# A change to a kernel

A Trainium2 kernel in Tile. Each change is traced through the code before it is run; then its result is given, and at the end why.

## The inputs

From the reference program:

~~~python
D_MODEL = 1024
BATCH = 1
SEQ = 128
DEPTH = 2
DEC_BATCH = 1
DEC_SEQ = 512
PAST_LEN = 128
GRID_W = 64
D_MIX = D_MODEL
MIX_W = D_MIX // 4
CHUNK = 128
EPS = 1e-6
SSD_HEAD_DIM = 64
SSD_HEADS = MIX_W // SSD_HEAD_DIM
SSD_GROUPS = 2
SSD_STATE = 64
SSD_CONV = 4
SSD_XBC = MIX_W + 2 * SSD_GROUPS * SSD_STATE
SSD_COLS = MIX_W + SSD_XBC + 2 * SSD_HEADS
RET_HEADS = 4
RET_HEAD_DIM = MIX_W // RET_HEADS
ROPE_BASE = 10000.0
RET_COLS = 4 * MIX_W
S5_GROUP_CH = 16
S5_GROUPS = MIX_W // S5_GROUP_CH
S5_STATE = 64
S5_COLS = MIX_W
LRU_BLOCKS = 4
LRU_BLOCK = MIX_W // LRU_BLOCKS
LRU_CONV = 4
LRU_C = 8.0
LRU_COLS = 2 * MIX_W
IN_COLS = SSD_COLS + RET_COLS + S5_COLS + LRU_COLS
D_FF = ((8 * D_MODEL // 3 + 127) // 128) * 128
FFN_CONV = 3
kernel_name = 'hybrid_diffusion_parallel_ssm_step'
_first_inputs = setup_inputs
_narrow_inputs = setup_inputs
~~~

The reference program's inputs, by name, type and shape:

~~~text
x_prompt: float32 [1, 128, 1024]
x_sample: float32 [1, 512, 1024]
state_ssd: float32 [1, 2, 2, 4, 64, 64]
state_ret: float32 [1, 2, 2, 4, 64, 64]
state_s5: float32 [1, 2, 2, 16, 64, 2]
state_lru: float32 [1, 2, 2, 256]
c: float32 [1, 1024]
c_ctx: float32 [1024]
norm1_w: float32 [2, 1024]
norm2_w: float32 [2, 1024]
mod_w: float32 [2, 1024, 6144]
mod_b: float32 [2, 6144]
w_in: float32 [2, 1024, 2568]
ssd_conv_w: float32 [2, 4, 512]
ssd_conv_b: float32 [2, 512]
ssd_dt_bias: float32 [2, 2, 4]
ssd_a_log: float32 [2, 2, 4]
ssd_d: float32 [2, 4]
ssd_norm_w: float32 [2, 256]
ret_gn_w: float32 [2, 256]
s5_lam_re: float32 [2, 2, 16, 64]
s5_lam_im: float32 [2, 2, 16, 64]
s5_log_step: float32 [2, 2, 16]
s5_b_re: float32 [2, 16, 64, 16]
s5_b_im: float32 [2, 16, 64, 16]
s5_c_re: float32 [2, 16, 16, 64]
s5_c_im: float32 [2, 16, 16, 64]
s5_d: float32 [2, 256]
s5_glu_w: float32 [2, 256, 512]
lru_conv_w: float32 [2, 4, 256]
lru_conv_b: float32 [2, 256]
lru_wa: float32 [2, 2, 4, 64, 64]
lru_ba: float32 [2, 2, 4, 64]
lru_wx: float32 [2, 2, 4, 64, 64]
lru_bx: float32 [2, 2, 4, 64]
lru_lambda: float32 [2, 2, 256]
w_out: float32 [2, 1024, 1024]
ffn_w_up: float32 [2, 1024, 5632]
ffn_conv_w: float32 [2, 3, 2816]
ffn_conv_b: float32 [2, 2816]
ffn_w_down: float32 [2, 2816, 1024]
final_norm_w: float32 [1024]
~~~

## The kernel

This version passes the check below. Parts that the changes do not touch are left out, as marked.

~~~python
from contextlib import ExitStack
import numpy as np
import concourse.bass as bass
import concourse.tile as tile
from concourse import mybir
from concourse._compat import with_exitstack
F32 = mybir.dt.float32
F32R = mybir.dt.float32r
I32 = mybir.dt.int32
AF = mybir.ActivationFunctionType
ALU = mybir.AluOpType
PSUM = bass.MemoryType.PSUM
DRAM = bass.MemoryType.DRAM
P = 128
NT = 640
PGW = 648
P0, S0 = 2, 133
EPS = 1e-6
L = 2
HALF = ((0, 320), (320, 320))
# ... lines 21 to 24 left out
TB = 161
RAWS, SPLITS = 4, 5
# ... lines 27 to 48 left out
def hybrid_kernel(ctx: ExitStack, tc: tile.TileContext, I, O, dbg=None):
    nc = tc.nc
    fresh, last = {}, {}
    sec = ["start"]
# ... lines 53 to 71 left out
    V, G, A, T, SP = Eng(nc.vector), Eng(nc.gpsimd), Eng(nc.scalar), Eng(nc.tensor), Eng(nc.sync)
# ... lines 73 to 77 left out
    smp = pool("sm")
# ... lines 79 to 83 left out
    def page(tag, dt=F32, name="pg"):
        t = pgp.tile([P, PGW], dt, tag=tag, name=name, bufs=PAGES[tag])
        fresh[t.tensor.name] = tag
        return t
    def paged(tag, shape, name, dt=F32):
        n = int(np.prod(shape))
        t = page(tag, dt, name)[:, :n]
        if len(shape) == 1:
            return t
        names = "abcd"[:len(shape)]
        return t.rearrange(f"p ({' '.join(names)}) -> p {' '.join(names)}", **dict(zip(names[1:], shape[1:])))
    def bank(tag):
        t = psp.tile([P, 512], F32, tag=tag, name=tag, bufs=BANKS[tag])
        fresh[t.tensor.name] = tag
        return t
    def r2f(ap):
        return ap.bitcast(F32)
    ct = cst.tile([P, NCST], F32, name="ct")
    SP.dma_start(ct, I["cst"])
    def C(name):
        o, w = CST[name]
        return ct[:, o:o + w]
# ... lines 106 to 116 left out
    idn = C("idn")
    def pr(l, name, i=0, n=None):
        o, w = PAR[name]
        return par[l][:, o + i:o + (w if n is None else i + n)]
# ... lines 121 to 128 left out
    def wsplit(ap, n, cut=512):
        out = []
        for c0 in range(0, n, cut):
            w = min(cut, n - c0)
            raw = wp.tile([P, 512], F32, tag="raw", name="raw", bufs=RAWS)
            SP.dma_start(raw[:, :w], ap[:, c0:c0 + w])
            hi = wp.tile([P, 512], F32R, tag="hi", name="hi", bufs=SPLITS)
            lo = wp.tile([P, 512], F32R, tag="lo", name="lo", bufs=SPLITS)
            A.copy(hi[:, :w], raw[:, :w])
            lo_i[0] += 1
            lo_eng[lo_i[0] % len(lo_eng)].tensor_tensor(lo[:, :w], raw[:, :w], r2f(hi[:, :w]), op=ALU.subtract)
            out.append((c0, c0 + w, hi, lo))
        return out
    def split(src, hi, lo, eng=None):
        A.copy(hi, src)
        (eng or G).tensor_tensor(lo, src, r2f(hi), op=ALU.subtract)
    def mm3(ps, wh, wl, mh, ml, first, last):
        T.matmul(ps, wh, mh, start=first, stop=False)
        T.matmul(ps, wh, ml, start=False, stop=False)
        T.matmul(ps, wl, mh, start=False, stop=last)
    def col_tile(w, act, nk=8, width=128, halves=(0, 1), col=None):
        col = col or (lambda k: k * width)
        old = sec[0]
        sec[0] = old + "*"
        out = [bank("mm") for _ in halves]
        for c0, c1, hi, lo in w:
            ks = [k for k in range(nk) if c0 <= col(k) < c1]
            for ps, h in zip(out, halves):
                o, n = HALF[h]
                for k in ks:
                    c = slice(col(k) - c0, col(k) - c0 + width)
                    mm3(ps[:width, :n], hi[:, c], lo[:, c], act[k][0][:, o:o + n], act[k][1][:, o:o + n],
                        k == 0, k == nk - 1)
        sec[0] = old
        return out
# ... lines 164 to 174 left out
    def mod_units(l, c):
        ps = bank("mod")
        for k in range(8):
            for i in range(2):
                raw = wp.tile([P, 512], F32, tag="raw", name="raw", bufs=RAWS)
# ... lines 180 to 187 left out
        tl = smp.tile([64, 16, 2], F32, tag="modtl", name="modtl")
        V.tensor_copy(tl, tt[64:128, :, 0:2])
        V.tensor_tensor(tl, tl, tt[0:64, :, 0:2], op=ALU.add)
        dst = modT[l][c]
        for j in range(2):
            src = tl[32 * j:32 * j + 32].rearrange("p (q b) c -> p q b c", b=4)
# ... lines 194 to 201 left out
    def filler(n=1):
        old = sec[0]
        sec[0] = "mod"
# ... lines 205 to 210 left out
        sec[0] = old
# ... lines 212 to 222 left out
        A.activation(q, ms, AF.Abs_reciprocal_sqrt, bias=c_eps)
        V.scalar_tensor_tensor(p, ms, EPS, q, op0=ALU.add, op1=ALU.mult)
        V.tensor_tensor(p, p, q, op=ALU.mult)
        V.scalar_tensor_tensor(out, p, -3.0, q, op0=ALU.add, op1=ALU.mult)
    class Norm:
# ... lines 228 to 230 left out
        def add(self, k, h):
# ... lines 232 to 236 left out
            sq = page("Y", name="nsq")[:, :n]
# ... lines 238 to 245 left out
        def apply(self, l, i, h, hh):
            am, sh = amul[l][i], modT[l][3 * i]
            o, n = HALF[h]
            for k in range(8):
                t = chp.tile([P, 320], F32, tag="nt", name="nt")
                hi, lo = [v[:, o:o + n] for v in hh[k]]
# ... lines 252 to 255 left out
                for a, w, c in CSEG[h]:
                    w = slice(a, a + w)
                    A.activation(hi[:, w], t[:, w], AF.Identity, bias=sh[:, k, c:c + 1])
                for a, w, c in CSEG[h]:
                    w = slice(a, a + w)
                    if k % 2:
                        A.activation(t[:, w], t[:, w], AF.Identity, bias=sh[:, k, c:c + 1])
                    else:
                        V.scalar_tensor_tensor(lo[:, w], t[:, w], sh[:, k, c:c + 1], r2f(hi[:, w]),
                                               op0=ALU.add, op1=ALU.subtract)
                if k % 2:
                    G.tensor_tensor(lo, t[:, :n], r2f(hi), op=ALU.subtract)
    def h_pages():
        return [(page("H", F32R, "hhi"), page("H", F32R, "hlo")) for _ in range(8)]
    def residual(m, h, ps, gate):
        o, n = HALF[h]
        for a, w, c in CSEG[h]:
            xs = x[m][:, o + a:o + a + w]
            V.scalar_tensor_tensor(xs, ps[:, a:a + w], gate[:, m, c:c + 1], xs, op0=ALU.mult, op1=ALU.add)
# ... lines 275 to 278 left out
    EVP = 400
    def evac(pss, pg, rows=P):
        with tc.high_priority(EVP):
            for h in range(2):
                o, n = HALF[h]
                A.copy(pg[:rows, o:o + n], pss[h][:rows, :n])
    def evac_padded(pss, pg):
        zero_pads(pg)
        with tc.high_priority(EVP):
# ... lines 288 to 299 stand in the diff
    cnt = [0]
    def sm(shape, dt=F32):
        cnt[0] += 1
        n = int(np.prod(shape))
        t = smp.tile([P, n], dt, tag=f"s16_{cnt[0] % 22}" if n <= 16 else f"s40_{cnt[0] % 12}", name="s")
        return t if len(shape) == 1 else t.rearrange("p (a b) -> p a b", b=shape[1])
    def s_tt(a, b, op, out=None):
        out = sm(a.shape[1:]) if out is None else out
        V.tensor_tensor(out, a, b, op=op)
# ... lines 309 to 318 left out
        V.scalar_tensor_tensor(out, a, s, b, op0=op0, op1=op1)
        return out
    M_, A_, S_ = ALU.mult, ALU.add, ALU.subtract
    MAGIC = 12582912.0
    def s_exp(xin, out=None):
        xc = s_ts(xin, 88.0, ALU.min, -87.0, ALU.max)
        k = s_ts(xc, 1.4426950408889634, M_, MAGIC, A_)
        s_ts(k, MAGIC, S_, out=k)
        r = s_stt(k, -0.693359375, xc, M_, A_, out=xc)
# ... lines 328 to 333 left out
        return s_tt(p, e.bitcast(F32), M_, out=out)
# ... lines 335 to 343 left out
        return s_ts(p, 2.0, M_, out=out)
# ... lines 345 to 349 left out
        return s_stt(y, 0.0, lg, ALU.max, A_, out=out)
    def s_sincos(th):
        k = s_ts(th, 0.6366197723675814, M_, MAGIC, A_)
        s_ts(k, MAGIC, S_, out=k)
# ... lines 354 to 364 left out
        cs = s_ts(p, 1.0, A_)
        f = s_ts(k, 0.25, M_, -0.375, A_)
        s_ts(f, MAGIC, A_, out=f)
        s_ts(f, MAGIC, S_, out=f)
# ... lines 369 to 385 left out
        s_tt(t1, t2, A_ if conj else S_, out=o[0])
# ... lines 387 to 392 left out
    for l in range(L):
        s5d.append((drm.tile([8, P, 512], F32, name=f"wb{l}"), drm.tile([8, P, 640], F32, name=f"wc{l}"),
# ... lines 395 to 398 left out
    def s5_prep(l):
        wb, wc, tb = s5d[l]
        def keep(name, shape):
            return smp.tile([P] + shape, F32, tag=f"k_{name}", name=name)
        step = keep("step", [16])
# ... lines 404 to 406 left out
        s_exp(s_tt(lre, step, M_), out=mag)
        cs, sn = s_sincos(s_tt(lim, step, M_))
# ... lines 409 to 420 left out
        s_tt(m2, m2, M_, out=s5m4[l])
# ... lines 422 to 430 left out
        s_tt(t1, rden, M_, out=cf[0])
        t1 = s_tt(s_tt(a[1][1], lre, M_), s_tt(nr, lim, M_), S_)
        s_tt(t1, rden, M_, out=cf[1])
        ap = (keep("apr", [16, 4]), keep("api", [16, 4]))
        cw = (keep("cwr", [16, 4]), keep("cwi", [16, 4]))
        for p in range(4):
            for d in range(2):
                j = 3 - p if d == 0 else p
                dst = [ap[i][:, 8 * d:8 * d + 8, j] for i in range(2)]
# ... lines 440 to 463 left out
        for d in range(2):
            for q in range(2):
# ... lines 466 to 482 left out
                for i in range(2):
                    V.tensor_copy(s5ph[l][:, i, o:o + 4], tab[i][:, :, 32])
                    dst = tb[4 * q:4 * q + 4, :, d, i, :].rearrange("q p c -> p q c")
# ... lines 486 to 491 left out
        for q in range(2):
# ... lines 493 to 501 left out
            ks = []
# ... lines 503 to 560 left out
            for i in range(4):
                for j in range(4):
                    dst = tt[32 * i:32 * i + 32, :, 32 * j:32 * j + 32]
# ... lines 564 to 572 left out
    def s5_mixer(l, hh, y):
# ... lines 574 to 578 left out
        tiles = first_tiles([I["w_in"][l, 4 + i] for i in range(2)], hh)
        for i in range(2):
# ... lines 581 to 587 left out
            for t0, n in ((0, 1), (1, 4)):
# ... lines 589 to 591 left out
                c0 = 33 * t0
# ... lines 593 to 596 left out
        def scans(g):
            q, pq = g // 4, g % 4
            u_ = uq[q][:, pq, :]
            wbt, tbt = page("B", name="wb"), page("B", name="tb")
            SP.dma_start(wbt[:, 0:512], wb[g])
            SP.dma_start(tbt[:, 0:644], tb[g].rearrange("p d i c -> p (d i c)"))
            tbv = tbt[:, 0:644].rearrange("p (d i c) -> p d i c", d=2, i=2)
            out = []
            for d in range(2):
                o = 8 * d + g
                ps = bank("b")
                mov = u_ if d == 0 else u_[:, ::-1]
                for i in range(2):
                    T.matmul(ps[:, TB * i:TB * i + TB], wbt[:, 256 * d + 128 * i:256 * d + 128 * i + 128], mov,
                             start=True, stop=True)
                pv = ps[:, 0:2 * TB].rearrange("p (i c) -> p i c", i=2)
                cb = tbv[:, d, 0:1, :].to_broadcast([P, 2, TB])
                sb = tbv[:, d, 1:2, :].to_broadcast([P, 2, TB])
                ta, rr = page("B", name="s5a"), page("B", name="s5r")
                tav = ta[:, 0:324].rearrange("p (i c) -> p i c", i=2)
                tb_ = ta[:, 324:646].rearrange("p (i c) -> p i c", i=2)
                s = 33 if d == 0 else 129
                V.tensor_tensor(tav[:, :, 1:162], pv, cb, op=M_)
                V.tensor_tensor(tb_, pv[:, ::-1, :], sb, op=M_)
                V.tensor_tensor(tav[:, 0, 1:162], tav[:, 0, 1:162], tb_[:, 0], op=A_)
                V.tensor_tensor(tav[:, 1, 1:162], tav[:, 1, 1:162], tb_[:, 1], op=S_)
                V.tensor_copy(tav[:, :, 0:s + 1:s], s5x0[l][:, :, o, :])
                rv = rr[:, 0:324].rearrange("p (i c) -> p i c", i=2)
                for i in range(2):
                    for a, b in ((0, s), (s, 162)):
                        V.tensor_tensor_scan(rv[:, i, a:b], s5m4[l][:, o:o + 1].to_broadcast([P, b - a]), tav[:, i, a:b],
                                             0.0, op0=M_, op1=A_)
                xa = rr[:, 324:646].rearrange("p (i c) -> p i c", i=2)
# ... lines 630 to 636 stand in the diff
            return out
        ytok = [None]
        def outs(g, xv):
            q, pq = g // 4, g % 4
            if pq == 0:
                ytok[0] = paged("B", [5, 128], "s5yt")
            yk = ytok[0]
            wct = page("B", name="wc")
            SP.dma_start(wct[:, 0:640], wc[g])
            ps = bank("b")
            T.matmul(ps[:, :TB], wct[:, 512:640], uq[q][:, pq, :], start=True, stop=False)
            for d in range(2):
                for i in range(2):
                    mov = xv[d][:, i, :] if d == 0 else xv[d][:, i, ::-1]
                    T.matmul(ps[:, :TB], wct[:, 256 * d + 128 * i:256 * d + 128 * i + 128], mov,
# ... lines 652 to 654 left out
            if pq == 3:
                yt.append(page("B", name="s5y"))
                for t0, n in ((0, 1), (1, 4)):
                    ps = bank("b")
                    for t in range(n):
                        T.transpose(ps[:, 128 * t:128 * t + 128], yk[:, t0 + t, :], idn)
                    A.copy(yt[q][:, 128 * t0:128 * (t0 + n)].rearrange("p (t c j) -> p t j c", j=4, c=32),
# ... lines 662 to 690 left out
    def lru_mixer(l, hh, y):
# ... lines 692 to 696 left out
        V.tensor_scalar(kk, kk, 2.0, None, op0=M_)
# ... lines 698 to 704 left out
        hs = []
        for i in range(2):
            yield
            pss = col_tile(wsplit(I["w_in"][l, i], 1024), hh)
            raw = page("A", name="lraw")
# ... lines 710 to 713 left out
            for d in range(2):
                o = 2 * d + i
                gt = []
                for ax in range(2):
                    t = page("A", name="lg")
                    for h in range(2):
                        ps = bank("a")
                        T.matmul(ps[:, 0:322], gw[d][:, ax, i, :], xr[:, 2 + 322 * h:324 + 322 * h], start=True, stop=True)
                        A.activation(t[:, 2 + 322 * h:324 + 322 * h], ps[:, 0:322], AF.Tanh, scale=0.5,
                                     bias=hb[:, 4 * ax + o:4 * ax + o + 1])
                    gt.append(t)
                tr, ti = gt[0][:, 2:2 + n], gt[1][:, 2:2 + n]
                th = page("A", name="lT")[:, 2:2 + n]
                A.activation(th, tr, AF.Tanh, scale=kk[:, o:o + 1], bias=kk[:, o:o + 1])
                A.activation(tr, tr, AF.Exp, scale=k2[:, o:o + 1], bias=k2[:, o:o + 1])
                A.activation(th, th, AF.Sqrt, scale=0.25)
# ... lines 730 to 734 left out
                hp = gt[1]
                ini = pr(l, "lri", o, 1)
                if d == 0:
                    G.tensor_copy(th[:, 130:131], ini)
                    V.tensor_tensor_scan(hp[:, 2:2 + n], tr, th, 0.0, op0=M_, op1=A_)
                    G.tensor_copy(st[:, d, i:i + 1], hp[:, 129:130])
                    h0 = hp
                else:
                    G.memset(tr[:, 643:644], 0.0)
                    G.tensor_copy(th[:, 643:644], ini)
                    V.tensor_tensor_scan(hp[:, 2:2 + n][:, ::-1], tr[:, ::-1], th[:, ::-1], 0.0, op0=M_, op1=A_)
                    G.tensor_copy(st[:, d, i:i + 1], hp[:, 2:3])
# ... lines 747 to 761 stand in the diff
        z = [paged(tag, [5, 128], name) for _ in range(2)]
# ... lines 763 to 807 stand in the diff
        na = s_exp(pr(l, "alog"))
        la = smp.tile([P, 5, 8], F32, tag="la", name="la")
        V.tensor_tensor(la, dt3, na.unsqueeze(1).to_broadcast([P, 5, 8]), op=M_)
        V.tensor_scalar(la, la, -1.0, None, op0=M_)
        ps = bank("c")
        T.matmul(ps[:, 0:40], C("triU"), la.rearrange("p a b -> p (a b)"), start=True, stop=True)
        T.matmul(ps[:, 40:80], C("triL"), la.rearrange("p a b -> p (a b)"), start=True, stop=True)
        T.matmul(ps[:, 80:120], C("ones"), la.rearrange("p a b -> p (a b)"), start=True, stop=True)
        cum = smp.tile([P, 5, 8], F32, tag="cum", name="cum")
        pv = ps[:, 0:120].rearrange("p (w a b) -> p w a b", w=3, b=8)
        V.tensor_copy(cum[:, :, 0:4], pv[:, 0, :, 0:4])
        V.tensor_copy(cum[:, :, 4:8], pv[:, 1, :, 4:8])
        tl = sm([5, 8])
        V.tensor_tensor(tl, pv[:, 2], cum, op=S_)
        A.activation(tl, tl, AF.Exp)
        tot = sm([5, 8])
        A.activation(tot, pv[:, 2], AF.Exp)
        cd = smp.tile([P, 5, 2, 2], F32, tag="scd", name="scd")
# ... lines 826 to 875 stand in the diff
                for d in range(2):
                    for g in range(2):
                        h = 4 * d + 2 * g + t
                        T.matmul(pf[:, 256 * d + 128 * g:256 * d + 128 * g + 128], la[:, k, h:h + 1].to_broadcast([P, 128]),
                                 C("triL" if d else "triU"), start=True, stop=True)
                ed = page("C", name="sE")
                e, dm = ed[:, 0:256], ed[:, 256:512]
                for g in range(2):
                    h = 2 * g + t
                    hs = slice(128 * g, 128 * g + 128)
# ... lines 886 to 921 stand in the diff
        nw = smp.tile([P, 2], F32, tag="snw", name="snw")
        V.tensor_scalar(nw, pr(l, "snw"), -0.5, None, op0=M_)
# ... lines 924 to 934 stand in the diff
            for t in range(2):
                yy = y[t][:, o:o + n]
                V.scalar_tensor_tensor(yy, yy, nw[:, t:t + 1], rs, op0=M_, op1=M_)
    def ret_mixer(l, hh, y):
        swap = [(i + 16) % 32 for i in range(32)]
        rtail = C("rtail").rearrange("p (d h) -> p d h", d=2)
# ... lines 941 to 1061 stand in the diff
            if l == 0 and i >= 1:
                filler(2)
        for n in gens:
            assert not step(n + str(l), gens[n])
        drain()
        if l == 0:
            mod_scale(0, 1)
        else:
            load_x(l)
        sec[0] = f"wout{l}"
        def parts(n):
            r = []
            for t in ys[n]:
                h, lo = page("H", F32R, "yhi"), page("H", F32R, "ylo")
                split(t[:, :NT], h[:, :NT], lo[:, :NT], V)
                r.append((h, lo))
            return r
        act = parts("lru") + parts("s5") + parts("ssd")
        for m in range(8):
            pss = col_tile(wsplit(I["w_o1"][l, m], 768, 384), act, nk=6)
            for h in range(2):
                residual(m, h, pss[h], modT[l][2])
        act = parts("ret")
        us = wsplit(I["w_o2"][l, 0], 1024) + wsplit(I["w_o2"][l, 1], 1024)
        norm = Norm()
        h2 = h_pages()
        for h in range(2):
            for m in range(8):
                pss = col_tile([(0, 512) + us[m // 2][2:]], act, nk=2, halves=(h,),
                               col=lambda k: (m % 2) * 256 + k * 128)
                residual(m, h, pss[0], modT[l][2])
# ... lines 1093 to 1098 left out
        for gi, gn in enumerate(GRP):
            aa = []
            sec[0] = f"up{l}"
            for k in range(gn):
                if f == 0:
                    gs = first_tiles([I["up"][l, 0], I["up"][l, 2]], h2)
                elif f > 1:
                    gs = [col_tile(wsplit(I["up"][l, 2 * f], 1024), h2)]
                filler()
# ... lines 1108 to 1114 stand in the diff
                a = page("Y", name="fa")
                for h in range(2):
                    o, n = HALF[h]
                    for b, w, s in SEG[h]:
                        V.tensor_tensor(a[:, o + b:o + b + w], c[:, s:s + w], pu[h][:, b:b + w], op=M_)
                ah, al = page("A", F32R, "fah"), page("A", F32R, "fal")
                split(a[:, :NT], ah[:, :NT], al[:, :NT], V)
                aa.append((ah, al))
                f += 1
            last = gi == len(GRP) - 1
            sec[0] = f"down{l}"
            ws = {}
            n2 = 4 if gn == 4 else 2
            for m, hs in [(m, (0, 1)) for m in range(8 - n2)] + [(m, (h,)) for h in range(2) for m in range(8 - n2, 8)]:
                if m not in ws:
                    ws[m] = wsplit(I["dn"][gi][l, m], gn * 128, 512 if gn == 4 else 384)
                pss = col_tile(ws[m], aa, nk=gn, halves=hs)
                for h, ps in zip(hs, pss):
# ... lines 1133 to 1136 left out
                if last and l + 1 < L and hs[-1] == 1:
                    SP.dma_start(xd[l + 1][m], x[m])
        sec[0] = "prep"
# ... lines 1140 to 1145 left out
    sec[0] = "init"
# ... lines 1147 to 1155 left out
    sec[0] = "prep"
# ... lines 1157 to 1159 left out
    sec[0] = "fin"
# ... lines 1161 to 1169 left out
def constants():
    c = np.zeros((P, NCST), np.float32)
    def put(name, v):
        o, w = CST[name]
        c[:, o:o + w] = np.asarray(v, np.float64).reshape(P, w)
# ... lines 1175 to 1179 left out
    blk = (i[:, None] // 64 == i[None, :] // 64) / 64.0
# ... lines 1181 to 1198 left out
    cd = np.zeros((P, 2, 2))
# ... lines 1200 to 1210 left out
    rot = np.zeros((2, P, 512), f32)
# ... lines 1212 to 1214 left out
        rot[0, p] = np.cos(ang.astype(np.float64))
        rot[1, p] = np.sin(ang.astype(np.float64)) * (-1.0 if d % 32 < 16 else 1.0)
    return c, rot
def layout(inp):
# ... lines 1219 to 1227 left out
    def cols(a):
        return np.swapaxes(a.reshape(a.shape[:-1] + (-1, P)), -1, -2)
    par = np.zeros((L, P, NPAR), np.float32)
    def put(name, v):
        o, w = PAR[name]
        par[:, :, o:o + w] = v.reshape(L, P, w)
# ... lines 1234 to 1275 left out
    rq, rk = tiles(r), tiles(r + 256)
# ... lines 1277 to 1323 left out
    yp, ys = y[:128][None], y[128:][None]
# ... lines 1325 to 1331 left out
    ssd = states(r["st_ssd"], lambda t, q: 2 * q + t)
    ret = states(r["st_ret"], lambda t, q: 2 * t + q)
    s5 = r["st_s5"].reshape(L, 2, 64, 2, 2, 8).transpose(0, 3, 5, 1, 2, 4).reshape(L, 2, 16, 64, 2)[None]
    lru = r["st_lru"].transpose(0, 2, 3, 1).reshape(L, 2, 256)[None]
    return tuple(np.ascontiguousarray(a) for a in (yp, ys, ssd, ret, s5, lru))
def kernel(**inputs):
# ... lines 1338 to 1340 left out
    arrays, I, O = {}, {}, {}
    for name, a in layout(inputs).items():
        arrays[f"in_{name}"] = a
        I[name] = nc.dram_tensor(f"in_{name}", a.shape, mybir.dt.from_np(a.dtype), kind="ExternalInput").ap()
    I["dn"] = [I.pop(f"dn{g}") for g in range(len(GRP))]
    for name, s in OUTS.items():
        O[name] = nc.dram_tensor(f"out_{name}", s, F32, kind="ExternalOutput").ap()
# ... lines 1348 to 1351 left out
~~~

## The check

Each version is built for the chip and then run in the instruction-level simulator with its race detector on. The run must end, and the outputs must be finite and agree with the reference within bounds. A version can fail by a data race, a semaphore race, a deadlock, NaN or inf, wrong values, a read of memory that it has not written, or a refusal by the build. The simulator fills memory that was never written with NaN and refuses most reads of bytes that still belong to an earlier tile. Tile gives a tile its slot at its first write; tiles of one tag take their slots in the order in which the code first writes them, while other ready work may be reordered; a deadlock over slots is found when the kernel is built.

## Change 1, to the kernel above

~~~diff
--- before.py
+++ after.py
@@ -288,12 +288,14 @@
             for h in range(2):
                 for a, w, d in SEG[h]:
                     A.copy(pg[:, d:d + w], pss[h][:, a:a + w])
-    def conv(src, dst, w, b, left, ntap):
+    def conv(src, dst, w, b, left, ntap, act=True):
         n = 643
         for i in range(ntap):
             s = src[:, 2 + i - left:2 + i - left + n]
             d = dst[:, 2:2 + n]
-            if i == 0:
+            if i == 0 and act:
+                A.activation(d, s, AF.Identity, scale=w[:, i:i + 1], bias=b)
+            elif i == 0:
                 V.tensor_scalar(d, s, w[:, i:i + 1], b, op0=ALU.mult, op1=ALU.add)
             else:
                 V.scalar_tensor_tensor(d, s, w[:, i:i + 1], d, op0=ALU.mult, op1=ALU.add)
@@ -630,7 +632,7 @@
                 V.tensor_tensor(xa, rv[:, :, 0:161], cb, op=M_)
                 G.tensor_tensor(tb_, rv[:, ::-1, 0:161], sb, op=M_)
                 V.tensor_tensor(xa[:, 0], xa[:, 0], tb_[:, 0], op=S_)
-                V.tensor_tensor(xa[:, 1], xa[:, 1], tb_[:, 1], op=A_)
+                G.tensor_tensor(xa[:, 1], xa[:, 1], tb_[:, 1], op=A_)
                 out.append(xa)
                 e = 32 if d == 0 else 161
                 G.tensor_copy(fin[:, d, :, g:g + 1], rv[:, :, e:e + 1])
@@ -747,15 +749,19 @@
                     V.tensor_tensor(hp[:, 2:646], hp[:, 2:646], h0[:, 2:646], op=A_)
             hs.append(hp)
         SP.dma_start(O["st_lru"][l], st)
+        yield
+        for i in range(2):
+            for a, w, s in ((0, 128, P0), (128, 512, S0)):
+                G.tensor_tensor(y[i][:, a:a + w], y[i][:, a:a + w], hs[i][:, s:s + w], op=M_)
+    def gates(l, hh, units, out, func):
         for i in range(2):
             yield
-            pss = col_tile(wsplit(I["w_in"][l, 2 + i], 1024), hh)
+            pss = col_tile(wsplit(I["w_in"][l, units[i]], 1024), hh)
             for h in range(2):
                 o, w = HALF[h]
                 with tc.high_priority(EVP):
-                    A.activation(y[i][:, o:o + w], pss[h][:, :w], AF.Gelu_apprx_tanh)
-            for a, w, s in ((0, 128, P0), (128, 512, S0)):
-                G.tensor_tensor(y[i][:, a:a + w], y[i][:, a:a + w], hs[i][:, s:s + w], op=M_)
+                    A.activation(out[i][:, o:o + w], pss[h][:, :w], func)
+        yield
     def chunk_cols(k):
         return P0 if k == 0 else S0 + 128 * (k - 1)
     def halves_tile(tag, name):
@@ -763,45 +769,57 @@
         for g in range(2):
             G.memset(z[g][:, :, 64 - 64 * g:128 - 64 * g], 0.0)
         return z
+    def tokens(src, cols, tag, put):
+        for k0, n in ((0, 1), (1, 4)):
+            ps = bank(tag)
+            for k in range(n):
+                c = cols(k0 + k)
+                T.transpose(ps[:, 128 * k:128 * k + 128], src[:, c:c + 128], idn)
+            put(ps[:, 0:128 * n].rearrange("p (k c) -> p k c", c=128), k0, n)
     def enter_states(tag, btag, src, t, lhs, rhs, cd, out):
         S = [paged(tag, [4, 128], "S") for _ in range(2)]
         for d in range(2):
             G.memset(S[d], 0.0)
             SP.dma_start(S[d][:, 3 * d], src[:, d, t])
-        cs = paged(tag, [4, 2, 64], "cs")
-        for k in range(5):
+        for d in range(2):
             ps = bank(btag)
-            T.matmul(ps[:, 0:256], lhs(k), rhs(k), start=True, stop=True)
-            pv = ps[:, 0:256].rearrange("p (d g c) -> p d g c", d=2, g=2)
-            for g in range(2):
-                rows = slice(64 * g, 64 * g + 64)
-                A.copy(out[rows] if k == 0 else cs[rows, k - 1], pv[rows, :, g, :])
-        for j in range(3):
-            for d in range(2):
+            for j in range(4):
+                k = 0 if j == 0 else j if d == 0 else 5 - j
+                T.matmul(ps[:, 128 * j:128 * j + 128], lhs[:, k], rhs[d][:, k], start=True, stop=True)
+            blk = [slice(64 * g, 64 * g + 64) for g in range(2)]
+            for j in range(3):
                 ck = j if d == 0 else 3 - j
                 nx = ck + 1 if d == 0 else ck - 1
-                for g in range(2):
-                    rows, cols = slice(64 * g, 64 * g + 64), slice(64 * g, 64 * g + 64)
-                    V.scalar_tensor_tensor(S[d][rows, nx, cols], S[d][rows, ck, cols], cd(d, ck + 1)[rows],
-                                           cs[rows, ck, d, :], op0=M_, op1=A_)
+                for b in blk:
+                    V.scalar_tensor_tensor(S[d][b, nx, b], S[d][b, ck, b], cd(d, ck + 1)[b],
+                                           ps[b, 128 * (j + 1):128 * (j + 2)][:, b], op0=M_, op1=A_)
+            for b in blk:
+                A.copy(out[b, d], ps[b, b])
         return S
     def ssd_mixer(l, hh, y):
-        dr = smp.tile([P, 64], F32, tag="dtraw", name="dtraw")
-        SP.dma_start(dr, I["w_dt"][l])
-        dh = smp.tile([P, 64], F32R, tag="dthi", name="dthi")
-        dl = smp.tile([P, 64], F32R, tag="dtlo", name="dtlo")
-        V.tensor_copy(dh, dr)
-        V.tensor_tensor(dl, dr, r2f(dh), op=S_)
+        dr = smp.tile([P, 8, 8], F32, tag="dtraw", name="dtraw")
+        SP.dma_start(dr, I["w_dt"][l].rearrange("p (k c) -> p k c", c=8))
+        dw = smp.tile([P, 8, 16], F32R, tag="dtw", name="dtw")
+        V.tensor_copy(dw[:, :, 0:8], dr)
+        V.tensor_tensor(dw[:, :, 8:16], dr, r2f(dw[:, :, 0:8]), op=S_)
         yield
-        pss = col_tile([(0, 64, dh, dl)], hh, width=8)
         dtc = page("C", name="dtc")
-        evac(pss, dtc, rows=8)
+        old = sec[0]
+        sec[0] = old + "*"
+        for o, n in HALF:
+            ps = bank("mm")
+            for k in range(8):
+                for j in range(2):
+                    T.matmul(ps[:16, :n], dw[:, k], hh[k][j][:, o:o + n], start=k + j == 0, stop=k + j == 8)
+            A.copy(dtc[0:16, o:o + n], ps[:16, :n])
+        sec[0] = old
         ps = bank("c")
         for t in range(5):
-            T.transpose(ps[:, 8 * t:8 * t + 8], dtc[0:8, 128 * t:128 * t + 128], idn[0:8, 0:8])
+            T.transpose(ps[:, 16 * t:16 * t + 16], dtc[0:16, 128 * t:128 * t + 128], idn[0:16, 0:16])
         raw = sm([5, 8])
-        V.tensor_tensor(raw, ps[:, :40].rearrange("p (a b) -> p a b", b=8),
-                        pr(l, "dtb").unsqueeze(1).to_broadcast([P, 5, 8]), op=A_)
+        pv = ps[:, :80].rearrange("p (a b) -> p a b", b=16)
+        V.tensor_tensor(raw, pv[:, :, 0:8], pr(l, "dtb").unsqueeze(1).to_broadcast([P, 5, 8]), op=A_)
+        V.tensor_tensor(raw, raw, pv[:, :, 8:16], op=A_)
         dt = smp.tile([P, 40], F32, tag="dt", name="dt")
         s_softplus(raw.rearrange("p a b -> p (a b)"), out=dt)
         dt3 = dt.rearrange("p (a b) -> p a b", b=8)
@@ -826,50 +844,46 @@
         for g in range(2):
             V.tensor_copy(cd[64 * g:64 * g + 64],
                           tot[64 * g:64 * g + 64].rearrange("p a (d g t) -> p a d g t", d=2, g=2)[:, :, :, g, :])
-        tw = smp.tile([P, 5, 2, 2, 2], F32, tag="tw", name="tw")
-        tl5, dt5 = [v.rearrange("p a (d g t) -> p a d t g", d=2, t=2) for v in (tl, dt3)]
+        tw = smp.tile([P, 2, 2, 2, 5], F32, tag="tw", name="tw")
+        tl5, dt5 = [v.rearrange("p a (d g t) -> p d t g a", d=2, t=2) for v in (tl, dt3)]
         for d in range(2):
-            V.tensor_tensor(tw[:, :, d], tl5[:, :, d], dt5[:, :, d], op=M_)
+            V.tensor_tensor(tw[:, d], tl5[:, d], dt5[:, d], op=M_)
         def conv_tile(u, i):
             pss = col_tile(wsplit(I["w_in"][l, u], 1024), hh)
             rw = page("C", name="sraw")
             evac_padded(pss, rw)
             xc = page("C", name="sxc")
             conv(rw, xc, pr(l, "scw", 4 * i, 4), pr(l, "scb", i, 1), 2, 4)
+            A.activation(xc[:, 2:645], xc[:, 2:645], AF.Silu)
             return xc
         yield
         bt = conv_tile(6, 2)
-        A.activation(bt[:, 2:645], bt[:, 2:645], AF.Silu)
         yield
         cr = conv_tile(7, 3)
         cz = [page("C", name="cz") for _ in range(2)]
         for g in range(2):
             G.memset(cz[g][64 - 64 * g:128 - 64 * g, 2:645], 0.0)
-            A.activation(cz[g][64 * g:64 * g + 64, 2:645], cr[64 * g:64 * g + 64, 2:645], AF.Silu)
+            A.copy(cz[g][64 * g:64 * g + 64, 2:645], cr[64 * g:64 * g + 64, 2:645])
         btok = paged("C", [5, 128], "btok")
-        for k in range(5):
-            ps = bank("c")
-            T.transpose(ps[:, 0:128], bt[:, chunk_cols(k):chunk_cols(k) + 128], idn)
-            A.copy(btok[:, k], ps[:, 0:128])
+        tokens(bt, chunk_cols, "c", lambda ps, k0, n: A.copy(btok[:, k0:k0 + n], ps))
         so = smp.tile([P, 2, 2, 64], F32, tag="sso", name="sso")
         for t in range(2):
             yield
             xt = conv_tile(8 + 2 * t, t)
-            A.activation(xt[:, 2:645], xt[:, 2:645], AF.Silu)
             xz = halves_tile("C", "xz")
-            for k in range(5):
-                ps = bank("c")
-                T.transpose(ps[:, 0:128], xt[:, chunk_cols(k):chunk_cols(k) + 128], idn)
+            def put(ps, k0, n):
                 for g in range(2):
-                    A.copy(xz[g][:, k, 64 * g:64 * g + 64], ps[:, 64 * g:64 * g + 64])
-            def rhs(k):
-                xs = paged("C", [2, 2, 64], "sxs")
+                    w = slice(64 * g, 64 * g + 64)
+                    A.copy(xz[g][:, k0:k0 + n, w], ps[:, :, w])
+            tokens(xt, chunk_cols, "c", put)
+            xs = [paged("C", [5, 128], "sxs") for _ in range(2)]
+            for d in range(2):
                 for g in range(2):
-                    G.tensor_tensor(xs[:, :, g], xz[g][:, k, 64 * g:64 * g + 64].unsqueeze(1).to_broadcast([P, 2, 64]),
-                                    tw[:, k, :, t, g].unsqueeze(2).to_broadcast([P, 2, 64]), op=M_)
-                return xs.rearrange("p d g b -> p (d g b)")
-            S = enter_states("C", "c", I["st_ssd"][l], t, lambda k: btok[:, k], rhs,
-                             lambda d, k: cd[:, k, d, t:t + 1], so[:, :, t])
+                    w = slice(64 * g, 64 * g + 64)
+                    G.tensor_tensor(xs[d][:, :, w], xz[g][:, :, w], tw[:, d, t, g].unsqueeze(2).to_broadcast([P, 5, 64]),
+                                    op=M_)
+            S = enter_states("C", "c", I["st_ssd"][l], t, btok, xs, lambda d, k: cd[:, k, d, t:t + 1], so[:, :, t])
+            gtag = "a" if t else "c"
             for k in range(5):
                 c0 = chunk_cols(k)
                 pf = bank("c")
@@ -886,36 +900,29 @@
                     V.tensor_scalar(e[:, hs], pf[:, hs], cum[:, k, h:h + 1], None, op0=S_)
                     V.scalar_tensor_tensor(e[:, hs], pf[:, 256 + 128 * g:384 + 128 * g], cum[:, k, 4 + h:5 + h], e[:, hs],
                                            op0=S_, op1=ALU.min)
-                    G.tensor_scalar(dm[:, hs], C("triL"), dt3[:, k, 4 + h:5 + h], None, op0=M_)
+                    A.activation(dm[:, hs], C("triL"), AF.Copy, scale=dt3[:, k, 4 + h:5 + h])
                     V.scalar_tensor_tensor(dm[:, hs], C("triU"), dt3[:, k, h:h + 1], dm[:, hs], op0=M_, op1=A_)
                 A.activation(e, e, AF.Exp)
-                mc = page("C", name="sM")
-                m, ce = mc[:, 0:256], mc[:, 256:512].rearrange("p (d c) -> p d c", d=2)
                 if k:
+                    if k % 2:
+                        ces = paged("C", [2, 2, 128], "sM")
+                    ce = ces[:, k % 2]
                     for g in range(2):
                         rows = slice(64 * g, 64 * g + 64)
                         A.activation(ce[rows], pf[rows].rearrange("p (d g c) -> p d g c", d=2, g=2)[:, :, g, :], AF.Exp)
-                        V.tensor_tensor(ce[rows], ce[rows],
-                                        cz[g][rows, c0:c0 + 128].unsqueeze(1).to_broadcast([64, 2, 128]), op=M_)
+                    V.tensor_tensor(ce, ce, cr[:, c0:c0 + 128].unsqueeze(1).to_broadcast([P, 2, 128]), op=M_)
                 G.tensor_tensor(e, e, dm, op=M_)
-                ps = bank("c")
+                ps = bank(gtag)
                 for g in range(2):
                     T.matmul(ps[:, 128 * g:128 * g + 128], bt[:, c0:c0 + 128], cz[g][:, c0:c0 + 128], start=True, stop=True)
-                V.tensor_tensor(m, e, ps[:, :256], op=M_)
-                ps = bank("c")
-                out = ps[:, 0:128]
+                V.tensor_tensor(dm, e, ps[:, :256], op=M_)
+                out = ps[:, 256:384]
                 for g in range(2):
-                    T.matmul(out, xz[g][:, k], m[:, 128 * g:128 * g + 128], start=g == 0, stop=g == 1 and k == 0)
+                    T.matmul(out, xz[g][:, k], dm[:, 128 * g:128 * g + 128], start=g == 0, stop=g == 1 and k == 0)
                 if k:
                     for d in range(2):
                         T.matmul(out, S[d][:, k - 1], ce[:, d], start=False, stop=d == 1)
                 V.scalar_tensor_tensor(xt[:, c0:c0 + 128], xt[:, c0:c0 + 128], pr(l, "sd", t, 1), out, op0=M_, op1=A_)
-            yield
-            pss = col_tile(wsplit(I["w_in"][l, 9 + 2 * t], 1024), hh)
-            for h in range(2):
-                o, n = HALF[h]
-                with tc.high_priority(EVP):
-                    A.activation(y[t][:, o:o + n], pss[h][:, :n], AF.Silu)
             for a, w, s in ((0, 128, P0), (128, 512, S0)):
                 V.tensor_tensor(y[t][:, a:a + w], y[t][:, a:a + w], xt[:, s:s + w], op=M_)
         SP.dma_start(O["st_ssd"][l], so)
@@ -924,11 +931,11 @@
         sq = [page("C", name="ssq") for _ in range(2)]
         for t in range(2):
             A.activation(sq[t][:, :NT], y[t][:, :NT], AF.Square, scale=1.0 / 16.0)
-        G.tensor_tensor(sq[0][:, :NT], sq[0][:, :NT], sq[1][:, :NT], op=A_)
         for h in range(2):
             o, n = HALF[h]
             ps = bank("c")
-            T.matmul(ps[:, :n], C("ones"), sq[0][:, o:o + n], start=True, stop=True)
+            for t in range(2):
+                T.matmul(ps[:, :n], C("ones"), sq[t][:, o:o + n], start=t == 0, stop=t == 1)
             rs = sq[1][:, o:o + n]
             p = chp.tile([P, 320], F32, tag="nt", name="srs")
             rsqrt_of(ps[:, :n], sq[0][:, o:o + n], p[:, :n], rs)
@@ -941,121 +948,141 @@
         rcd = C("rcd").rearrange("p (d t) -> p d t", d=2)
         rrow = C("rrow").rearrange("p (d t c) -> p d t c", d=2, t=2)
         so = smp.tile([P, 2, 2, 64], F32, tag="rso", name="rso")
-        vz = None
-        for t in range(2):
-            cosp, sinp = page("A", name="rcos"), page("A", name="rsin")
-            SP.dma_start(cosp[:, :512], I["rot"][0])
-            SP.dma_start(sinp[:, :512], I["rot"][1])
-            qk = []
-            for i in range(2):
-                yield
-                pss = col_tile(wsplit(I["w_in"][l, 12 + (0 if t == 0 else 4) + i], 1024), hh)
-                q = page("A", name="rq")
-                evac(pss, q)
-                sw = page("A", name="rsw")
-                V.stream_shuffle(sw[:, :512], q[:, 128:640], swap)
-                V.tensor_tensor(sw[:, :512], sw[:, :512], sinp[:, :512], op=M_)
-                G.tensor_tensor(q[:, 128:640], q[:, 128:640], cosp[:, :512], op=M_)
-                V.tensor_tensor(q[:, 128:640], q[:, 128:640], sw[:, :512], op=A_)
-                qk.append(q)
-            q, kx = qk
-            if t == 0:
-                yield
-                units = wsplit(I["w_in"][l, 14], 1024) + wsplit(I["w_in"][l, 15], 1024)
-                vz = [halves_tile("A", "vz") for _ in range(2)]
-                for c in range(5):
-                    ps = bank("a")
-                    for k in range(8):
-                        hi, lo = units[k // 2][2:]
-                        w = slice((k % 2) * 256, (k % 2) * 256 + 256)
-                        mh, ml = [v[:, 128 * c:128 * c + 128] for v in hh[k]]
-                        T.matmul(ps[:, :256], mh, hi[:, w], start=k == 0, stop=False)
-                        T.matmul(ps[:, :256], mh, lo[:, w], start=False, stop=False)
-                        T.matmul(ps[:, :256], ml, hi[:, w], start=False, stop=k == 7)
-                    for i in range(2):
-                        for g in range(2):
-                            w = slice(64 * g, 64 * g + 64)
-                            A.copy(vz[i][g][:, c, w], ps[:, 128 * i + 64 * g:128 * i + 64 * g + 64])
+        cosp, sinp = page("A", name="rcos"), page("A", name="rsin")
+        SP.dma_start(cosp[:, :512], I["rot"][0])
+        SP.dma_start(sinp[:, :512], I["rot"][1])
+        def rotated(u):
+            pss = col_tile(wsplit(I["w_in"][l, u], 1024), hh)
+            q = page("A", name="rq")
+            evac(pss, q)
+            sw = page("A", name="rsw")
+            V.stream_shuffle(sw[:, :512], q[:, 128:640], swap)
+            V.tensor_tensor(sw[:, :512], sw[:, :512], sinp[:, :512], op=M_)
+            G.tensor_tensor(q[:, 128:640], q[:, 128:640], cosp[:, :512], op=M_)
+            V.tensor_tensor(q[:, 128:640], q[:, 128:640], sw[:, :512], op=A_)
+            return q
+        def attend(t, q, kx):
             ktok = paged("A", [5, 128], "ktok")
-            for k in range(5):
-                ps = bank("a")
-                T.transpose(ps[:, 0:128], kx[:, 128 * k:128 * k + 128], idn)
-                A.copy(ktok[:, k], ps[:, 0:128])
-            def rhs(k):
-                vs = paged("A", [2, 2, 64], "rvs")
+            tokens(kx, lambda k: 128 * k, "b", lambda ps, k0, n: A.copy(ktok[:, k0:k0 + n], ps))
+            vs = [paged("A", [5, 128], "rvs") for _ in range(2)]
+            for d in range(2):
                 for g in range(2):
-                    G.tensor_tensor(vs[:, :, g], vz[t][g][:, k, 64 * g:64 * g + 64].unsqueeze(1).to_broadcast([P, 2, 64]),
-                                    rtail[:, :, 2 * t + g].unsqueeze(2).to_broadcast([P, 2, 64]), op=M_)
-                return vs.rearrange("p d g b -> p (d g b)")
-            S = enter_states("A", "a", I["st_ret"][l], t, lambda k: ktok[:, k], rhs,
-                             lambda d, k: rcd[:, d, t:t + 1], so[:, :, t])
+                    w = slice(64 * g, 64 * g + 64)
+                    A.activation(vs[d][:, :, w], vz[t][g][:, :, w], AF.Copy, scale=rtail[:, d, 2 * t + g:2 * t + g + 1])
+            S = enter_states("A", "b", I["st_ret"][l], t, ktok, vs, lambda d, k: rcd[:, d, t:t + 1], so[:, :, t])
             qz = []
             for g in range(2):
                 q_ = page("A", name="qz")
                 G.memset(q_[64 - 64 * g:128 - 64 * g, 0:NT], 0.0)
                 A.copy(q_[64 * g:64 * g + 64, 0:NT], q[64 * g:64 * g + 64, 0:NT])
                 qz.append(q_)
-            for k in range(5):
-                cs = slice(128 * k, 128 * k + 128)
-                ps = bank("a")
+            qe = [paged("A", [4, 128], "qe") for _ in range(2)]
+            for d in range(2):
+                G.tensor_tensor(qe[d], q[:, 128:640].rearrange("p (k c) -> p k c", c=128),
+                                rrow[:, d, t, :].unsqueeze(1).to_broadcast([P, 4, 128]), op=M_)
+            ms = {}
+            for ks in ((0, 1), (2, 3), (4,)):
+                ps = bank("b")
+                m = paged("A", [2, 256], "rM")
+                for j, k in enumerate(ks):
+                    cs = slice(128 * k, 128 * k + 128)
+                    for g in range(2):
+                        o = 256 * j + 128 * g
+                        T.matmul(ps[:, o:o + 128], kx[:, cs], qz[g][:, cs], start=True, stop=True)
+                    ms[k] = m[:, j]
+                n = len(ks)
+                V.tensor_tensor(m[:, 0:n], ps[:, 0:256 * n].rearrange("p (k c) -> p k c", c=256),
+                                C("rdec")[:, 256 * t:256 * t + 256].unsqueeze(1).to_broadcast([P, n, 256]), op=M_)
+            for k0, n in ((0, 1), (1, 4)):
+                ps = bank("b")
+                for k in range(k0, k0 + n):
+                    out = ps[:, 128 * (k - k0):128 * (k - k0) + 128]
+                    for g in range(2):
+                        T.matmul(out, vz[t][g][:, k], ms[k][:, 128 * g:128 * g + 128], start=g == 0,
+                                 stop=g == 1 and k == 0)
+                    if k:
+                        for d in range(2):
+                            T.matmul(out, S[d][:, k - 1], qe[d][:, k - 1], start=False, stop=d == 1)
+                A.copy(y[t][:, 128 * k0:128 * (k0 + n)], ps[:, 0:128 * n])
+        yield
+        q = rotated(12)
+        yield
+        kx = rotated(13)
+        yield
+        units = wsplit(I["w_in"][l, 14], 1024) + wsplit(I["w_in"][l, 15], 1024)
+        vz = [halves_tile("B", "vz") for _ in range(2)]
+        for c0 in (0, 2, 4):
+            n = min(2, 5 - c0)
+            ps = bank("b")
+            old = sec[0]
+            sec[0] = old + "*"
+            for c in range(n):
+                for k in range(8):
+                    hi, lo = units[k // 2][2:]
+                    w = slice((k % 2) * 256, (k % 2) * 256 + 256)
+                    mh, ml = [v[:, 128 * (c0 + c):128 * (c0 + c) + 128] for v in hh[k]]
+                    o = ps[:, 256 * c:256 * c + 256]
+                    T.matmul(o, mh, hi[:, w], start=k == 0, stop=False)
+                    T.matmul(o, mh, lo[:, w], start=False, stop=False)
+                    T.matmul(o, ml, hi[:, w], start=False, stop=k == 7)
+            sec[0] = old
+            for i in range(2):
                 for g in range(2):
-                    T.matmul(ps[:, 128 * g:128 * g + 128], kx[:, cs], qz[g][:, cs], start=True, stop=True)
-                mq = page("A", name="rM")
-                m, qe = mq[:, 0:256], mq[:, 256:512].rearrange("p (d c) -> p d c", d=2)
-                V.tensor_tensor(m, ps[:, 0:256], C("rdec")[:, 256 * t:256 * t + 256], op=M_)
-                ps = bank("a")
-                out = ps[:, 0:128]
-                for g in range(2):
-                    T.matmul(out, vz[t][g][:, k], m[:, 128 * g:128 * g + 128], start=g == 0, stop=g == 1 and k == 0)
-                if k:
-                    for d in range(2):
-                        G.tensor_tensor(qe[:, d], q[:, cs], rrow[:, d, t, :], op=M_)
-                        T.matmul(out, S[d][:, k - 1], qe[:, d], start=False, stop=d == 1)
-                A.copy(y[t][:, cs], out)
+                    w = 128 * i + 64 * g
+                    A.copy(vz[i][g][:, c0:c0 + n, 64 * g:64 * g + 64],
+                           ps[:, 0:256 * n].rearrange("p (c w) -> p c w", w=256)[:, :, w:w + 64])
+        attend(0, q, kx)
+        yield
+        q = rotated(16)
+        yield
+        kx = rotated(17)
+        gg = [page("A", name="rg") for _ in range(2)]
+        gt = gates(l, hh, (18, 19), gg, AF.Silu)
+        next(gt)
+        for _ in range(2):
+            yield
+            next(gt)
+        attend(1, q, kx)
         SP.dma_start(O["st_ret"][l], so)
         nw = smp.tile([P, 2], F32, tag="rnw", name="rnw")
         V.tensor_scalar(nw, pr(l, "gnw"), -0.5, None, op0=M_)
         for t in range(2):
-            gg = page("A", name="rg")
-            yield
-            pss = col_tile(wsplit(I["w_in"][l, 18 + t], 1024), hh)
-            for h in range(2):
-                o, n = HALF[h]
-                with tc.high_priority(EVP):
-                    A.activation(gg[:, o:o + n], pss[h][:, :n], AF.Silu)
             sq = page("A", name="rsq")
             for h in range(2):
                 o, n = HALF[h]
-                ps = bank("a")
+                ps = bank("b")
                 T.matmul(ps[:, :n], C("cen"), y[t][:, o:o + n], start=True, stop=True)
                 A.copy(y[t][:, o:o + n], ps[:, :n])
                 A.activation(sq[:, o:o + n], ps[:, :n], AF.Square)
-                ps = bank("a")
+                ps = bank("b")
                 T.matmul(ps[:, :n], C("j64"), sq[:, o:o + n], start=True, stop=True)
                 rs = chp.tile([P, 320], F32, tag="nt", name="rrs")
                 p = chp.tile([P, 320], F32, tag="nt", name="rrp")
                 rsqrt_of(ps[:, :n], sq[:, o:o + n], p, rs)
                 V.scalar_tensor_tensor(rs, rs, nw[:, t:t + 1], y[t][:, o:o + n], op0=M_, op1=M_)
-                V.tensor_tensor(y[t][:, o:o + n], rs, gg[:, o:o + n], op=M_)
+                V.tensor_tensor(y[t][:, o:o + n], rs, gg[t][:, o:o + n], op=M_)
     def step(name, g):
         old = sec[0]
         sec[0] = name
         more = next(g, 0) is None
         sec[0] = old
         return more
-    ORDER = ["s5", "ssd", "ssd", "lru", "ssd", "ssd", "lru", "ssd", "lru", "lru", "ssd", "ssd",
-             "ret", "ret", "ret", "ret", "ret", "ret", "ret"]
+    ORDER = "s5 ssd lru ssd lru gb ssd gb lru z ssd z ssd ret ret ret ret ret ret ret".split()
     def layer(l, norm):
         sec[0] = f"norm{l}"
         hh = h_pages()
         for h in range(2):
             norm.apply(l, 0, h, hh)
-        ys, gens = {}, {}
-        for n, f in (("s5", s5_mixer), ("lru", lru_mixer), ("ssd", ssd_mixer), ("ret", ret_mixer)):
-            ys[n] = [page("Y", name="y" + n) for _ in range(2)]
-            gens[n] = f(l, hh, ys[n])
-            step(n + str(l), gens[n])
+        ys = {n: [page("Y", name="y" + n) for _ in range(2)] for n in ("s5", "lru", "ssd", "ret")}
+        gens = {"s5": s5_mixer(l, hh, ys["s5"]), "lru": lru_mixer(l, hh, ys["lru"]), "ssd": ssd_mixer(l, hh, ys["ssd"]),
+                "ret": ret_mixer(l, hh, ys["ret"]), "gb": gates(l, hh, (2, 3), ys["lru"], AF.Gelu_apprx_tanh),
+                "z": gates(l, hh, (9, 11), ys["ssd"], AF.Silu)}
+        for n in gens:
+            if n != "ret":
+                step(n + str(l), gens[n])
         for i, n in enumerate(ORDER):
+            if n == "ret" and "ret" not in ORDER[:i]:
+                step(n + str(l), gens[n])
             step(n + str(l), gens[n])
             if i == 0 and l == 0:
                 load_x(0)
@@ -1108,7 +1135,7 @@
                 raw = page("Y", name="fraw")
                 evac_padded(gs.pop(0), raw)
                 c = page("Y", name="fc")
-                conv(raw, c, pr(l, "fcw", 3 * f, 3), pr(l, "fcb", f, 1), 1, 3)
+                conv(raw, c, pr(l, "fcw", 3 * f, 3), pr(l, "fcb", f, 1), 1, 3, False)
                 A.activation(c[:, 2:645], c[:, 2:645], AF.Silu)
                 pu = col_tile(wsplit(I["up"][l, 2 * f + 1], 1024), h2)
                 filler()
~~~

### Trace

1. The diff, hunk by hunk.
- `conv`: tap 0 moves to ScalarE unless `act` is False; pages `src`, `dst`.
- `scans`: one add moves to GpSimd, pages `ta` and `rr`.
- `lru_mixer`: gate projections leave for a generator `gates`; a new `yield` precedes the multiply.
- `tokens`: batched transposes, up to four in a bank.
- `enter_states`: one bank per direction, `cs` page gone, PSUM read directly.
- `ssd_mixer`: `dtw` [P,8,16]; transposed `tw`; `cr` kept; `xs` two pages; `ces` shared by two chunks; `gtag`; scores and output share a bank; norm sum moves to TensorE.
- `ret_mixer`: `vz` in tag B, bank tag "b", batched `vs`, `qe`, `m`.
- `ORDER` and `layer`: new schedule. FFN `conv` passes False.

2. `conv`. `A.activation(d, s, AF.Identity, scale=w[:, i:i + 1], bias=b)` gives w*s+b, as the old tensor_scalar did. The Trainium skill (ScalarE: Activation LUTs) allows [128,1] pointers for scale and bias. Tap 0 writes all 643 columns before tap 1 reads `d`. Closed.

3. `scans`. Are both operands of the GpSimd add in SBUF? `xa` is a view of `rr` and `tb_` of `ta`, both pages. Legal.

4. Generator counts. `gates` has three yields. The initial step reaches the first, two "gb" steps run units 2 and 3, and the closing step exhausts it. `lru` has three printed yields. Steps: initial, i=0, i=1, multiply. The old ORDER gave it four for four printed yields, so the omitted lines likely hide none. Is the gate written before the multiply? ORDER reads `lru ssd lru gb ssd gb lru`: both "gb" precede the third "lru". Closed.

5. `ssd` has five yields (dt, bt, cr, t=0, t=1) and five ORDER entries after the initial step. Segment t=0 multiplies `y[0]` in the fourth ssd. ORDER there reads `z ssd z ssd`, so unit 9 fills `y[0]` before the fourth and unit 11 fills `y[1]` before the fifth. A swap here would have read unwritten pages; the order is right.

6. `ret` has yields before 12, 13, 14, 16 and 17, plus two in the `for _ in range(2)` loop: seven. First entry steps twice, six more follow: eight segments, so the assert holds. `next(gt)` runs three times: prime, unit 18, unit 19. Both `gg` pages are filled before the final multiply.

7. The dt projection. `start=k + j == 0` holds only at k=0, j=0; `stop=k + j == 8` only at k=7, j=1. Rows 0:8 carry the high weights and 8:16 the low ones. Transposes land at 16t, columns 0 to 79. `raw` takes `pv[:, :, 0:8]` plus the bias, then adds `pv[:, :, 8:16]`; each VectorE instruction has one PSUM input. `dtc` is written on 0:320 and 320:640 before columns up to 639 are read. Closed.

8. `enter_states`. For d=0, slots j=0..3 hold chunks 0,1,2,3; for d=1, chunks 0,4,3,2. At j=0, d=1: ck=3, nx=2, `cd(d, 4)`, slot 1 = chunk 4; old `cs[3]` was chunk 4. At j=2, d=1: ck=1, nx=0, slot 3 = chunk 2; old `cs[1]` was chunk 2. `out[b, d]` takes slot 0's diagonal block. The four matmuls are finished single-matmul groups. The Trainium skill (PSUM) says a later `first_mm` clears bits, not data, so slots 0 to 2 survive.

9. `tw` is (d,t,g,a). `tw[:, d, t, g].unsqueeze(2)` is [P,5,1] broadcast to [P,5,64], matching `xs[d][:, :, w]`; all 128 columns are filled by g=0,1. `tokens` gives k0=0,n=1 and k0=1,n=4: 512 columns, one bank. Closed.

10. The SSD chunk. k=1: `ces` new, `ce=ces[:, 1]`; k=2: same page, `ces[:, 0]`; k=3: new; k=4: `ces[:, 0]`. k=0 never uses it. Both row halves are written by the exponentials before the full-height multiply by `cr`, which `conv_tile` has passed through Silu. Do scores in ps 0:256 collide with `out` in 256:384? The output matmuls read `dm`, which VectorE writes from the scores, so the scores have been consumed. One group is open at a time. `AF.Copy` with a pointer scale writes `dm`; the page on activation gives scale as a pointer operand generally, though its Copy handling is not detailed.

11. Slots of tag C. Before, in t=0: bt, cz 2, btok (needed again at t=1), xt, xz 2, S 2, ed, mc = 11. After: cr stays too, so bt, cr, cz 2, btok, xt, xz 2, S 2 = 10, plus ed and ces = 12. Could they avoid overlapping? At k=2 `ces` waits for that chunk's state matmuls, which accumulate after matmuls needing that chunk's `dm` in ed. Thus 12 are required at once. While entering states: 10 plus xs 2 = 12, though xs[0] may free before S[1] is written. The size of `PAGES["C"]` is left out. The passing code proves 11, not 12; this is an open risk, not a finding.

12. Slots of tag A in `attend`. At the second `m`: cos, sin, kx, S 2, qz 2, qe 2, m 2 = 11. At the third `m`, its write follows the last score matmul, so kx and qz are dead: cos, sin, S 2, qe 2, m 3 = 9. In t=1 `gg` replaces cos and sin. Before: vz 4, q, kx, ktok, rvs, S 2, cs = 11 at most, and vz 4, q, kx, qz 2, S 2, mq = 11 in the chunk loop. No growth.

13. Tag B takes four `vz` pages. s5 has run its ORDER entry long before; `scans` alone keeps wb, tb, s5a, s5r, so at least four slots exist. Bank "b" never needs two open tiles here: each is evacuated before the next depends on it.

14. Retention arithmetic. `vz` loop: c0=0,2,4 with n=2,2,1; groups are consecutive in a bank. Four split units fit SPLITS=5. `ms[k]=m[:, j]` for (0,1),(2,3),(4); the multiply reads only 256n written columns. `qe[d][:, k - 1]` equals q columns 128k times `rrow`. Output groups for k=1..4 close one after another, and `A.copy` moves 512 columns at 128.

15. Norm of SSD. `sq[0]` and `sq[1]` are summed by two matmuls with start at t=0, stop at t=1. For h=0 `rs` overwrites `sq[1][:, 0:320]` after both matmuls feed `ps`; h=1 reads 320:640. Closed.

16. Weighing. Indices, yields, PSUM groups and engine legality close on printed lines. The riskiest new access is `y[t]` read in the SSD multiply, closed by `z ssd z ssd` in ORDER. The likeliest fault left is a slot deadlock in tag C, should it have exactly 11 pages. The forecast is a pass, with deadlock as the alternative.

Verdict before the run: it passes the check (chance of passing: 69 in 100).

### Result

The version passed the check.

## Why change 1 passed

A near version read memory that it had not written, or went out of bounds:

~~~text
RuntimeError: Attempt to read data for sbuf tensor ylru_1322 (id: 363) accessed memory that's potentially conflicting with
  - nsq_176 (line 85, id: 55)
~~~

From that version to this one:

~~~diff
--- before.py
+++ after.py
@@ -750,4 +750,5 @@
             hs.append(hp)
         SP.dma_start(O["st_lru"][l], st)
+        yield
         for i in range(2):
             for a, w, s in ((0, 128, P0), (128, 512, S0)):
@@ -1067,5 +1068,5 @@
         sec[0] = old
         return more
-    ORDER = "s5 ssd lru ssd lru gb ssd ssd gb z ssd z ret ret ret ret ret ret ret".split()
+    ORDER = "s5 ssd lru ssd lru gb ssd gb lru z ssd z ssd ret ret ret ret ret ret ret".split()
     def layer(l, norm):
         sec[0] = f"norm{l}"
~~~

The likeliest break is the order of writer and reader now that the gate projections live in `gates`. `y[i]` of the LRU is written only when a "gb" step runs, and `lru_mixer` multiplies it by `hs[i]` in place. The printed `yield` after `SP.dma_start(O["st_lru"][l], st)` splits that multiply off. The steps are then: initial, i=0, i=1, multiply. In ORDER, `lru ssd lru gb ssd gb lru`, both "gb" steps come before the third "lru", so units 2 and 3 are written first.

The near version lacks the `yield`. Its second "lru" step runs i=1 and falls straight into the multiply, before any "gb" step. The simulator then refuses the read of `ylru_1322`, whose bytes still belong to `nsq_176`, another page of tag "Y".

Its ORDER had a second fault, which the message does not name: `gb ssd ssd gb z ssd z` puts the fourth "ssd" before the first "z", so `y[0]` would be read unwritten there too (not run). The new `z ssd z ssd` cures it.

The deciding rule, that most reads of bytes owned by an earlier tile are refused, comes from the message and the stated check. The generator order comes from the code.

On a chip. No chip run of this version is shown, and a pass in the simulator leaves that open.

The trace in hindsight. The forecast was right. Step 4 decided it: three printed yields, and both "gb" steps before the third "lru". Step 5 closed the same risk for "z". Step 11 rested on the left-out `PAGES["C"]`; its counts of 11 before and 12 after stand recounted, and the pass settles that no slot deadlock follows. The last step named the SSD multiply as the riskiest read, while the near run met the LRU one first; step 4 had already covered that one.

To carry over. When a producer is moved out of a generator into another that a schedule list steps, count the yields of each and write out which segment each entry runs, checking that every write of the shared page comes before the segment that reads it.
